# A change to a kernel

A Trainium2 kernel in raw Bass. Each change is traced through the code before it is run; then its result is given, and at the end why.

## The inputs

From the reference program:

~~~python
D_MODEL = 1024
BATCH = 1
SEQ = 256
DEPTH = 1
DEC_BATCH = 8
DEC_SEQ = 8
PAST_LEN = 2048
PAGE_SIZE = 128
D_MIX = D_MODEL
H_A = 4
DK_A = D_MIX // 2 // H_A
DV_A = D_MIX // 2 // H_A
H_B = 4
DV_B = D_MIX // 2 // H_B
DK_B = DV_B // 2
CONV_W = 4
CONV_CH = H_A * (2 * DK_A + DV_A)
CHUNK = 64
N_EXPERTS = 32
TOP_K = 4
D_FF = D_MODEL
SWIGLU_LIMIT = 7.0
SWIGLU_ALPHA = 1.702
MOE_BLOCK = 128
PLE_DIM = 256
EPS = 1e-6
NEG = -1e30
SPLITS = (CONV_CH, H_A * DV_A, H_A, H_A,
          H_B * DK_B, H_B * DK_B, H_B * DV_B, H_B * DV_B, H_B, H_B)
IN_W = sum(SPLITS)
kernel_name = "hymba_gdn_mlstm_moe_ple_step"
~~~

The reference program's inputs, by name, type and shape:

~~~text
x_prompt: float32 [1, 256, 1024]
x_sample: float32 [8, 8, 1024]
p_prompt: float32 [1, 1, 256, 256]
p_sample: float32 [1, 8, 8, 256]
state_conv: float32 [1, 8, 3, 1536]
state_gdn: float32 [1, 8, 4, 128, 128]
state_mlstm_c: float32 [1, 8, 4, 64, 128]
state_mlstm_n: float32 [1, 8, 4, 64]
state_mlstm_m: float32 [1, 8, 4]
norm_attn_g: float32 [1, 1024]
w_in: float32 [1, 1024, 3600]
conv_w: float32 [1, 4, 1536]
gdn_a_log: float32 [1, 4]
gdn_dt_bias: float32 [1, 4]
gdn_norm_g: float32 [1, 128]
mlstm_i_bias: float32 [1, 4]
mlstm_f_bias: float32 [1, 4]
mlstm_norm_g: float32 [1, 512]
w_out: float32 [1, 1024, 1024]
norm_moe_g: float32 [1, 1024]
router_w: float32 [1, 1024, 32]
router_b: float32 [1, 32]
expert_w_gu: float32 [1, 32, 1024, 2048]
expert_b_gu: float32 [1, 32, 2048]
expert_w_down: float32 [1, 32, 1024, 1024]
expert_b_down: float32 [1, 32, 1024]
norm_ple_g: float32 [1, 1024]
ple_gate_w: float32 [1, 1024, 1024]
ple_w: float32 [1, 256, 1024]
final_norm_g: float32 [1024]
~~~

## The kernel

This version passes the check below. Parts that the changes do not touch are left out, as marked.

~~~python
from contextlib import ExitStack
import concourse.bass as bass
from concourse import mybir
F32 = mybir.dt.float32
I32 = mybir.dt.int32
F32R = mybir.dt.float32r
ALU = mybir.AluOpType
ACT = mybir.ActivationFunctionType
AX = mybir.AxisListType.X
P = 128
D = 1024
KD = D // P
# ... lines 13 to 21 left out
NTOK = TP + NSEQ * LS
ROWS = [128, 128, 64]
OFF = [0, 128, 256]
NE = 32
TOPK = 4
# ... lines 27 to 32 stand in the diff
NOV = 24
NB = NE + NOV
SLOTW = 2048
# ... lines 36 to 43 left out
def bc(ap, axis, n):
    v = ap.unsqueeze(axis)
    shape = list(v.shape)
    shape[axis] = n
    return v.to_broadcast(shape)
def build(nc, a, o):
    with ExitStack() as ctx:
        sems = {}
        def sb(name, shape, dt=F32):
            return ctx.enter_context(nc.sbuf_tensor(name, shape, dt))
        def sem(name):
            if name not in sems:
                sems[name] = ctx.enter_context(nc.semaphore(name))
            return sems[name]
        ring = sb("ring", [P, NSLOT * SLOTW])
        X = sb("X", [P, 3, D])
# ... lines 60 to 64 left out
        SC = sb("SC", [P, 16, H * P])
        pT = sb("pT", [P, 2, NTOK])
        ident = sb("ident", [P, P])
        ones = sb("ones", [P, P])
        upto = sb("upto", [P, P])
        upto_s = sb("upto_s", [64, 64])
        before = sb("before", [P, P])
# ... lines 72 to 81 left out
        iota_i = sb("iota_i", [P, SL], I32)
        iota_s = sb("iota_s", [P, SL])
# ... lines 84 to 86 left out
        rbias = sb("rbias", [P, NE])
# ... lines 88 to 104 left out
        nst = sb("nst", [P, 4, 3])
# ... lines 106 to 109 left out
        epsc = sb("epsc", [P, 2])
        bgu = sb("bgu", [P, 16, NE])
# ... lines 112 to 118 stand in the diff
        etabf = sb("etabf", [P, NB])
        etab = sb("etab", [P, NB], I32)
# ... lines 121 to 123 left out
        PB = [ctx.enter_context(nc.psum_tensor(f"bank{i}", [P, 512], F32)) for i in range(8)]
# ... lines 125 to 153 left out
        scf = SC[:, :, :].rearrange("p b x -> p (b x)")
        vexp_m = [scf[0:64, 512 * i:512 * i + 512].rearrange("p (s v) -> p s v", s=4) for i in range(H)]
# ... lines 156 to 158 left out
        def half(i, j):
# ... lines 160 to 179 left out
        M_NUM = scf[:, 7 * 512:7 * 512 + H * 129].rearrange("p (h v) -> p h v", h=H)
# ... lines 181 to 194 left out
        def etake(n):
# ... lines 196 to 198 left out
            return scf[:, e_at - n:e_at]
        SEL = etake(3 * SL).rearrange("p (t s) -> p t s", t=3)
        SELG = etake(3 * P).rearrange("p (t h s) -> p t h s", t=3, h=2)
        SELT = etake(3 * P)
        xrow = etake(512)
        xg = etake(512).rearrange("p (j h s) -> p j h s", j=4, h=2)
        hS = etake(FF)
        gt = etake(KD * SL).rearrange("p (k s) -> p k s", k=KD)
        ut = etake(KD * SL).rearrange("p (k s) -> p k s", k=KD)
        sg = etake(KD * SL).rearrange("p (k s) -> p k s", k=KD)
        act_t = etake(KD * SL).rearrange("p (k s) -> p k s", k=KD)
        yS = etake(512)
        act_l = xg.rearrange("p j h s -> p (j h s)").rearrange("p (k s) -> p k s", k=KD)
        gT = etake(NTOK)
        xT_flat = xT[:, :, :].rearrange("p c t -> p (c t)")
        bdr = xT_flat[:, 0:512]
        xg1 = yS.rearrange("p (j h s) -> p j h s", j=4, h=2)
        tb = [xT_flat[:, 1024 + 768 * i:1024 + 768 * (i + 1)].rearrange("p (j e) -> p j e", j=NOV) for i in range(2)]
# ... lines 217 to 222 stand in the diff
        plw = scf[:, 5888:7936].rearrange("p (k n) -> p k n", k=2)
        lgp = scf[:, 2048:2048 + NTOK]
        ptk = scf[:, 3072:3072 + 3 * PLE].rearrange("p (t d) -> p t d", t=3)
        pw = [Sf[:, D * t:D * t + D] for t in range(3)]
        gsc = [scf[:, 3 * D + 512 * i:3 * D + 512 * (i + 1)] for i in range(2)]
# ... lines 228 to 240 left out
        def load_pair(eng, e, c):
            dst = ring[:, c * SLOTW:(c + 2) * SLOTW]
            src = w_gu[e, :, (FIRST[c] if type(e) is int and e == 0 else c) // 2, :] if c < NGU else w_dn[e, :, (c - NGU) // 2, :]
            eng.dma_start(dst, src).then_inc(sem(f"w_full{c}"), 16)
        def used(b, c):
            if type(b) is int and b == 0:
# ... lines 247 to 262 left out
        LG, POS = 0, 128
        CONSTS = {"consts0": 1, "consts1": 2, "consts2": 3}
# ... lines 265 to 273 stand in the diff
            for t in range(3):
                sp.dma_start(X[0:ROWS[t], t, :], tok_dram(x_in, t)).then_inc(sem(f"x_in{t}"), 16)
            sp.dma_start(srow[0:24, 0:1536], a["state_conv"].rearrange("o b w c -> (o b w) c")).then_inc(sem("rows_in"), 16)
            sp.dma_start(srow[32:64, 0:2048], a["expert_b_gu"].rearrange("o e n -> (o e) n")).then_inc(sem("rows_in"), 16)
            for g, (_, c0) in enumerate(GROUPS):
# ... lines 279 to 292 left out
                if g == 1:
                    sp.wait_ge(sem("consts"), CONSTS["consts1"])
# ... lines 295 to 306 left out
                    sp.dma_start(rbias[:, :], a["router_b"].to_broadcast([P, NE])).then_inc(sem("moe_in"), 16)
# ... lines 308 to 333 left out
            sp.dma_start(o["gdn_s"].rearrange("o s h k v -> k (o s h) v"), S.rearrange("p s h v -> p (s h) v"))\
                .then_inc(sem("S_stored"), 16)
# ... lines 336 to 345 left out
            sp.wait_ge(sem("Cs_done"), 3)
# ... lines 347 to 353 left out
            sp.wait_ge(sem("routed"), ROUTED["tables"])
# ... lines 355 to 383 left out
            sp.wait_ge(sem("S_stored"), 16)
            sp.wait_ge(sem("out"), 16 * (3 + 4))
        @block.gpsimd
        def _(pool):
            n = [0]
            def link(ins):
                n[0] += 1
                ins.then_inc(sem("pool_chain"), 1)
                pool.wait_ge(sem("pool_chain"), n[0])
# ... lines 393 to 395 left out
            def fill(ap, v):
                link(nc.gpsimd.memset(ap, v))
            fill(ident[:], 0.0)
            keep(ident[:], [[-1, P]], 0, 1, 1.0, ALU.not_equal)
            fill(nst[:], 1.0)
            nc.gpsimd.memset(ones[:], 1.0).then_inc(sem("consts"), 1)
            fill(epsc[:, 0:1], EPS)
            fill(epsc[:, 1:2], float(DK) * EPS)
# ... lines 404 to 408 left out
            fill(g16[:], 0.0)
            fill(w16[:, :, 16:32], 0.0)
# ... lines 411 to 416 stand in the diff
                pool.wait_ge(sem(ready), count)
                sh = list(in_.shape)
                e = mhalf[0:sh[0], :] if len(sh) == 2 else None
                nc.gpsimd.tensor_tensor(out, in_, e.to_broadcast(sh), ALU.pow).then_inc(sem(done), 1)
            for t in range(3):
                rsqrt("ms0", t + 1, "rs0", nst[0:ROWS[t], 2, t:t + 1], nst[0:ROWS[t], 1, t:t + 1])
# ... lines 423 to 435 left out
            fill(before[:], 1.0)
            keep(before[:], [[1, P]], -1, -1, 0.0)
# ... lines 438 to 456 left out
                keep(v, [[-2 * s, nb], [0, s]], 0, 1, 0.0)
                keep(v, [[2 * s, nb], [0, s]], s - 1, -1, 0.0)
# ... lines 459 to 465 stand in the diff
                if i >= 2:
                    pool.wait_ge(sem("nrm"), i - 1)
# ... lines 468 to 481 left out
            for t in range(3):
                R = ROWS[t]
                rsqrt("ms", 1 + t, "rs", nst[0:R, 2, t:t + 1], nst[0:R, 1, t:t + 1])
            for i in range(6):
                t = [2, 0, 1, 2, 0, 1][i]
                rsqrt("ms", 4 + i, "rs", nst[0:ROWS[t], 2, t:t + 1], nst[0:ROWS[t], 1, t:t + 1])
        @block.tensor
        def _(pe):
# ... lines 490 to 493 left out
            pe.wait_ge(sem("consts"), CONSTS["consts0"])
# ... lines 495 to 530 left out
            def gate_columns():
                pe.wait_ge(sem("small_in"), 96)
                pe.wait_ge(sem("pcol"), 1)
                pe.wait_ge(sem("consts"), CONSTS["consts1"])
                for i in range(2):
                    for g in range(4):
                        last = mm(PB[0][32 * g:32 * g + 32, 0:NTOK], w16[:, 4 * i + g, :], xT[:, 4 * i + g, :], start=(i == 0), stop=(i == 1),
                                  skip_group_check=True)
# ... lines 539 to 560 left out
            def fill(n):
                for _ in range(n):
                    if filled[0] < limit[0]:
                        project(filled[0] // KD, filled[0] % KD)
                        filled[0] += 1
            def norm_pair(p):
                if p == 0:
                    pe.wait_ge(sem("rows_out"), 2)
                for i in (2 * p, 2 * p + 1):
# ... lines 570 to 572 left out
                    mm(PB[1 + i % 2][:, 0:NTOK], ones[:], SC[:, 4 + i % 2, 0:NTOK], start=True, stop=True).then_inc(sem("nrm"), 1)
# ... lines 574 to 582 left out
            pe.wait_ge(sem("consts"), CONSTS["consts2"])
# ... lines 584 to 603 left out
            def prepare(t):
# ... lines 605 to 607 left out
                mm(PB[0][0:R, 0:4 * R], ones[0:R, 0:R], B_DG[t][0:R, :, 0:R], start=True, stop=True).then_inc(sem("R_ps"), 1)
# ... lines 609 to 699 left out
                        pe.wait_ge(sem("A"), t + 1)
# ... lines 701 to 727 left out
            def router_part(b, c0, c1):
                for i in range(2):
                    for g in range(4):
                        last = mm(PB[b][32 * g:32 * g + 32, c0:c1], rw[:, 4 * i + g, :], xT[:, 4 * i + g, c0:c1], start=(i == 0), stop=(i == 1),
                                  skip_group_check=True)
                last.then_inc(sem("lg_part"), 1)
            def gdn_u(t):
                R = ROWS[t]
                out = PB[1][0:R, :] if t < 2 else PB[3][64:128, :]
                for h in range(H):
                    last = mm(out[:, P * h:P * h + P], B_W[t][0:R, h, 0:R], B_VB[t][0:R, h, :], start=(h == 0), stop=(t == 0),
                              skip_group_check=True)
# ... lines 740 to 793 left out
            def m_scores(t):
                R, tk = ROWS[t], slice(OFF[t], OFF[t] + ROWS[t])
                pe.wait_ge(sem("diag"), DIAG[f"m{t}"])
                mm(PB[C_BANK[t]][0:R, 0:4 * R], ones[0:R, 0:R], M_DG[0:R, :, 0:R], start=True, stop=True).then_inc(sem("C_ps"), 1)
# ... lines 798 to 803 left out
            def m_old_state_sample():
# ... lines 805 to 807 left out
                for q in range(2):
                    for j in range(4):
                        for hh in range(2):
                            for g in range(2):
                                i = 4 * g + j
                                last = mm(PB[1][64 * hh + 32 * g:64 * hh + 32 * g + 32, 129 * q:129 * q + 129],
                                          strip(2 * H + 2 * q + hh, i), Cs[:, i, q, :], start=(j == 0), stop=(j == 3),
                                          skip_group_check=True)
# ... lines 816 to 834 left out
            def m_old_state(t):
                pe.wait_ge(sem("kw"), t + 1)
# ... lines 837 to 841 left out
            def m_update(t):
# ... lines 843 to 847 left out
                last.then_inc(sem("dC_ps"), 1)
            def m_forget_sample():
                pe.wait_ge(sem("fx"), 1)
                mm(PB[6][:, 0:NSEQ * H], ones[0:64, :], fx[:].rearrange("p s h -> p (s h)"), start=True, stop=True)\
                    .then_inc(sem("ft_ps"), 1)
            def m_update_sample(q, hh):
# ... lines 854 to 856 left out
                    last = mm(PB[CS_BANKS[q][n]][:, :], M_KW[32 * n:32 * n + 32, 2 * q + hh, :], vexp_m[2 * q + hh][32 * n:32 * n + 32, :, :],
                              start=(hh == 0), stop=(hh == 1))
# ... lines 859 to 864 stand in the diff
                last.then_inc(sem("dC_ps"), 1)
            def m_turn(t):
# ... lines 867 to 936 left out
            last.then_inc(sem("turned"), 1)
            gdn_state_update(2)
            pe.wait_ge(sem("x1"), 4)
            pe.wait_ge(sem("taken"), TAKEN["pT"])
            turn_rows_x(0, (0, 6))
# ... lines 942 to 947 stand in the diff
                              start=(k == 0), stop=(k == KD - 1), skip_group_check=True)
            last.then_inc(sem("x1_ps"), 1)
# ... lines 950 to 956 left out
            def ple_step(t, n, k):
                ins = mm(PB[PW_BANKS[t][n]][0:ROWS[t], :], pT[:, k, OFF[t]:OFF[t] + ROWS[t]], plw[:, k, 512 * n:512 * n + 512],
                         start=(k == 0), stop=(k == 1))
                if k == 1:
                    ins.then_inc(sem("pw_ps"), 1)
            def ple_sample():
                for k in range(2):
                    for n in range(2):
                        last = mm(PB[5][64 * n:64 * n + 64, :], pT[:, k, 256:320], plw[:, k, 512 * n:512 * n + 512],
                                  start=(k == 0), stop=(k == 1), skip_group_check=True)
                last.then_inc(sem("pw_ps"), 2)
            pe.wait_ge(sem("lg_sb"), 2)
            for t in range(3):
                last = mm(PB[6][0:ROWS[t], LG + NE * t:LG + NE * t + NE], lgp[:, OFF[t]:OFF[t] + ROWS[t]], stack[:, :], start=True, stop=True)
            last.then_inc(sem("lg_ps"), 1)
# ... lines 972 to 991 stand in the diff
                    for h in range(2):
                        last = mm(PB[7][SL * h:SL * h + SL, :], SEL[:, t, :], XS[:, t, 512 * h:512 * h + 512],
                                  start=(t == 0), stop=(t == 2), skip_group_check=True)
                last.then_inc(sem("xrow_ps"), 1)
            def turn_rows(b):
                pe.wait_ge(sem("xrow"), b + 1)
                for j in range(4):
                    last = turn(PB[7][:, P * j:P * j + P], xrow[:, spread(j, 2)], ident[:, :])
                last.then_inc(sem("xg_ps"), 1)
            def turn_select(b, bank):
                pe.wait_ge(sem("selg"), b + 1)
                for t in range(3):
                    last = turn(PB[bank][:, P * t:P * t + P], SELG[:, t, :, :].rearrange("p h s -> p (h s)"), ident[:, :])
# ... lines 1005 to 1012 stand in the diff
                if i:
                    pe.wait_ge(sem("xrow"), 1)
                else:
                    pe.wait_ge(sem("taken"), TAKEN["half"])
                for j in (2 * i, 2 * i + 1):
                    last = turn(PB[2 if i else 7][:, P * j:P * j + P], xrow[:, spread(j, 2)], ident[:, :])
                last.then_inc(sem("xg_ps" if i else "turned"), 1)
            def scatter(b, bias=False, pw=0):
# ... lines 1021 to 1026 left out
                for t in Y_ORDER:
                    for d in range(2 if t == 2 else 1):
                        for h in range(2):
                            r = (h + d) % 2
                            out = PB[Y_BANKS[t][h]]
                            if t < 2:
                                last = mm(out[:, :], SELT[SL * h:SL * h + SL, P * t:P * t + P], yS[SL * h:SL * h + SL, :],
                                          start=True, stop=not bias, skip_group_check=bias)
                            else:
                                last = mm(out[64 * r:64 * r + 64, 0:256], SELT[SL * h:SL * h + SL, 256:320],
                                          yS[SL * h:SL * h + SL, 256 * r:256 * r + 256], start=True, stop=not bias, skip_group_check=True)
                    if not bias:
                        last.then_inc(sem("x2_ps"), 1)
            def bias_rows():
                pe.wait_ge(sem("moe_in"), 112)
                for t in Y_ORDER:
                    for h in range(2):
                        out = PB[Y_BANKS[t][h]]
                        if t < 2:
                            g = 2 * t + h
                            last = mm(out[:, :], gT[NE * g:NE * g + NE, P * t:P * t + P], bdr[NE * g:NE * g + NE, :],
                                      start=False, stop=True, skip_group_check=True)
                        else:
                            for r in range(2):
                                g = 2 * r + h
                                last = mm(out[64 * r:64 * r + 64, 0:256], gT[NE * g:NE * g + NE, 256:320],
# ... lines 1053 to 1064 left out
            def down_chunk(b, c, at, hid):
# ... lines 1066 to 1068 left out
                for kk in range(2):
                    for h in range(2):
                        last = mm(PB[4][SL * h:SL * h + SL, :], hid[:, 2 * (c - NGU) + kk, :], w[:, D * kk + 512 * h:D * kk + 512 * h + 512],
                                  start=(c == NGU and kk == 0), stop=(c == NCK - 1 and kk == 1), skip_group_check=True)
                last.then_inc(sem("w_used"), 1)
            def turn_hidden(b):
                pe.wait_ge(sem("hS"), b + 1)
                if not (type(b) is int and b == 0):
# ... lines 1077 to 1084 left out
            def turn_gates():
# ... lines 1086 to 1089 left out
                last.then_inc(sem("turned"), 1)
            def expert(b, bias=False, ple=None, pw=0):
                pe.wait_ge(sem("xg"), b + 1)
                for c in range(NGU):
                    up_chunk(b, c, xg)
                    if c == 3:
                        scatter(b - 2, bias, pw)
                        if bias:
                            bias_rows()
                    if c == 5:
                        gather(b + 1, 2)
                pe.wait_ge(sem("x2"), 6 * (b - 1) + 7)
                down(b - 1)
                if ple:
                    for k in range(2):
                        ple_step(*ple, k)
                turn_rows(b + 1)
# ... lines 1107 to 1117 stand in the diff
            turn_half(1)
            up_chunk(0, 2, xg)
            up_chunk(0, 3, xg)
# ... lines 1121 to 1123 left out
            up_chunk(0, 5, xg)
            turn_rows(1)
# ... lines 1126 to 1131 stand in the diff
            up_chunk(1, 0, xg1)
            up_chunk(1, 1, xg1)
# ... lines 1134 to 1143 left out
            for b in range(2, BIAS_AT + 1):
                expert(b, b == BIAS_AT, PW_AT.get(b), PW_DONE.get(b, 0))
            rest = pe.value_load(ntot[0:1, 0:1], min_val=NE - 2, max_val=NB - 3)
            with pe.Fori(0, rest - BIAS_AT) as i:
                expert(i + BIAS_AT + 1)
# ... lines 1149 to 1161 left out
            def sum_slots(t, start, stop):
                for h in range(2):
                    last = mm(PB[SUMB[t][h]][0:ROWS[t], :], SELT[SL * h:SL * h + SL, OFF[t]:OFF[t] + ROWS[t]],
                              yS[SL * h:SL * h + SL, :], start=start, stop=stop, skip_group_check=True)
# ... lines 1166 to 1208 left out
        def _(act):
            A = nc.scalar.activation
            n = [0]
            def link(ins):
                n[0] += 1
                ins.then_inc(sem("act_chain"), 1)
                act.wait_ge(sem("act_chain"), n[0])
# ... lines 1216 to 1224 left out
            act.wait_ge(sem("consts"), CONSTS["consts0"])
# ... lines 1226 to 1230 left out
            A(pcol[:, :], PB[0][:, 0:77], ACT.Copy).then_inc(sem("pcol"), 1)
# ... lines 1232 to 1236 left out
            A(bgu[:].rearrange("p c e -> p (c e)"), PB[2][:, :], ACT.Copy).then_inc(sem("rows_out"), 1)
# ... lines 1238 to 1240 left out
            A(beta[:], g16[:, :, 4:8], ACT.Exp, scale=-1.0).then_inc(sem("expg"), 1)
            A(coef[:, 0:4], bc16[:, 0:4], ACT.Exp).then_inc(sem("expg"), 1)
# ... lines 1243 to 1285 left out
            def roots(p):
                for i in (2 * p, 2 * p + 1):
# ... lines 1288 to 1291 left out
                    A(SC[:, 2 + i % 2, 0:NTOK], PB[1 + i % 2][:, 0:NTOK], ACT.Sqrt, bias=epsc[:, 1:2] if q else epsc[:, 0:1],
                      scale=float(DK) if q else 1.0).then_inc(sem("nrm_out"), 1)
            def decay(t):
                R = ROWS[t]
                act.wait_ge(sem("edarg"), t + 1)
                A(B_ED[t][0:R, :, 0:R], B_ED[t][0:R, :, 0:R], ACT.Exp).then_inc(sem("ed"), 1)
            for j in range(LATE):
# ... lines 1299 to 1305 left out
                if j == 22:
                    act.wait_ge(sem("strips"), 1)
                    A(strip_rows(0), qkv[:, 0:H, 256:320].rearrange("p h (s i) -> p h s i", i=LS), ACT.Copy)
                    A(strip_rows(2 * H), qm[:, :, 256:320].rearrange("p h (s i) -> p h s i", i=LS), ACT.Copy).then_inc(sem("strips"), 1)
# ... lines 1310 to 1320 left out
                if j == 3:
                    act.wait_ge(sem("exarg"), 1)
                    A(ex[:].rearrange("p t g -> p (t g)"), ex[:].rearrange("p t g -> p (t g)"), ACT.Exp).then_inc(sem("expx"), 1)
                    act.wait_ge(sem("cum"), 1)
                    A(egx[:].rearrange("p s g -> p (s g)"), PB[0][:, 64:128], ACT.Exp).then_inc(sem("expx"), 1)
                if j == 13:
                    act.wait_ge(sem("silu"), NCH)
                    act.wait_ge(sem("conv"), NCH)
                    for c in range(3):
                        act.wait_ge(sem("cnewT"), 4 * c + 4)
                        A(crow[0:27, 512 * c:512 * c + 512], PB[3 + c][0:27, :], ACT.Copy).then_inc(sem("crow"), 4)
            def ps(b, R, w):
                return PB[b][0:R, :].rearrange("p (h x) -> p h x", h=H)[:, :, 0:w]
            def take_weights(t):
                act.wait_ge(sem("wT_ps"), t)
                if t == 1:
                    A(B_WT[1][:, :, :], ps(2, P, P), ACT.Copy, scale=-1.0).then_inc(sem("wT"), 1)
                else:
                    A(strip_rows(H), ps(2, P, 64).rearrange("p h (s i) -> p h s i", i=LS), ACT.Copy, scale=-1.0).then_inc(sem("wT"), 1)
            def take_values(t):
# ... lines 1341 to 1346 left out
                A(B_VN[t][0:R, :, :], src, ACT.Copy).then_inc(sem("vnew"), 1)
            def take_scores(t):
                R = ROWS[t]
                act.wait_ge(sem("sT_ps"), t + 1)
                A(M_ST[0:R, :, 0:R], ps(5, R, R), ACT.Copy).then_inc(sem("sT"), 1)
            def decay_scores(t):
                R = ROWS[t]
                act.wait_ge(sem("marg"), t + 1)
                A(ms[0:R, t, EINT:EMT + 1, :], ms[0:R, t, EINT:EMT + 1, :], ACT.Exp).then_inc(sem("mexp"), 1)
                A(M_P[0:R, :, 0:R], M_P[0:R, :, 0:R], ACT.Exp).then_inc(sem("pexp"), 1)
            def decay_weights(t):
                R = ROWS[t]
                act.wait_ge(sem("warg"), t + 1)
                A(ms[0:R, t, WL:FT + 1, :], ms[0:R, t, WL:FT + 1, :], ACT.Exp).then_inc(sem("wexp"), 1)
# ... lines 1361 to 1363 left out
            A(Sp, ps(3, P, P), ACT.Copy).then_inc(sem("Sp_done"), 1)
# ... lines 1365 to 1369 left out
            act.wait_ge(sem("dC_ps"), 1)
            A(Cp, PB[4][:, 0:258].rearrange("p (q v) -> p q v", q=2), ACT.Copy).then_inc(sem("Cp_done"), 1)
# ... lines 1372 to 1381 left out
            for h in range(H):
                for s in range(NSEQ):
                    last = A(S[:, s, h, :], S[:, s, h, :], ACT.Copy, scale=egx[:, s, h:h + 1])
# ... lines 1385 to 1387 left out
            for q in range(2):
                for s in range(NSEQ):
                    last = A(Cs[:, s, q, :], Cs[:, s, q, :], ACT.Copy, scale=ftp[:, s, q:q + 1])
                last.then_inc(sem("decayed"), 1)
            junk = scf[:, 4480:5504]
            act.wait_ge(sem("mixT_ps"), 6)
            for t in range(3):
# ... lines 1395 to 1398 left out
                if t == 0:
                    act.wait_ge(sem("turned"), TURNED["pT_ps"])
                    for k in range(2):
                        last = A(pT[:, k, :], PB[PT_BANKS[k]][:, 0:NTOK], ACT.Copy)
                    last.then_inc(sem("taken"), 1)
            act.wait_ge(sem("dS_ps"), 2 + H)
            for t in range(3):
                A(XS[0:ROWS[t], t, :], X[0:ROWS[t], t, :], ACT.Copy).then_inc(sem("XN"), 1)
            def ple_out(t, n):
                R = ROWS[t]
# ... lines 1409 to 1417 stand in the diff
            def take_hidden(b):
                act.wait_ge(sem("w_used"), used(b, NGU - 1))
                A(hS[:, 0:512], PB[0][:, :], ACT.Copy)
                A(hS[:, 512:1024], PB[1][:, :], ACT.Copy).then_inc(sem("hS"), 1)
            def take_select(b, bank):
                act.wait_ge(sem("selT_ps"), b + 1)
                A(SELT, PB[bank][:, 0:3 * P], ACT.Copy).then_inc(sem("selT"), 1)
            def take_y(b):
                act.wait_ge(sem("w_used"), used(b + 1, NCK - 1))
                A(yS, PB[4][:, :], ACT.Copy).then_inc(sem("yS"), 1)
# ... lines 1428 to 1430 left out
            def expert(b):
                gate(b - 1)
                take_rows(b + 1)
                take_hidden(b)
                take_y(b - 1)
                take_select(b - 1, 5)
# ... lines 1437 to 1448 stand in the diff
            take_hidden(1)
            take_y(0)
            take_select(0, 6)
            for b in range(2, 7):
                expert(b)
# ... lines 1454 to 1456 left out
            with act.Fori(0, rest - 6) as i:
                expert(i + 7)
# ... lines 1459 to 1468 left out
            A(yS, PB[4][:, :], ACT.Copy).then_inc(sem("yS"), 1)
# ... lines 1470 to 1474 left out
            for i in range(6):
# ... lines 1476 to 1482 left out
                A(gsc[i % 2][0:R, :], PB[SUMB[t][m]][r0:r0 + R, :], ACT.Sigmoid, scale=nst[0:R, 2, t:t + 1]).then_inc(sem("gate"), 1)
# ... lines 1484 to 1486 left out
                if i >= 4:
                    act.wait_ge(sem("x3"), i + 1)
                    A(XS[:, 1, 512 * m:512 * m + 512], X[:, 1, 512 * m:512 * m + 512], ACT.Square, scale=1.0 / 32.0,
                      accum_out=nst[:, 0, m:m + 1]).then_inc(sem("ss"), 1)
        @block.vector
        def _(dve):
            V = nc.vector
            n = [0]
            def link(ins):
                n[0] += 1
                ins.then_inc(sem("dve_chain"), 1)
                dve.wait_ge(sem("dve_chain"), n[0])
            def tell(ins, name, by=1):
                ins.then_inc(sem(name), by)
# ... lines 1501 to 1510 left out
            def xT_out(nth, t, gain, banks):
                R = ROWS[t]
                for hb in range(2):
                    dve.wait_ge(sem("xsT"), 6 * nth + 2 * t + hb + 1)
                    src = PB[banks[hb]][:, :].rearrange("p (k x) -> p k x", k=4)[:, :, 0:R]
                    tell(V.tensor_tensor(xT[:, 4 * hb:4 * hb + 4, OFF[t]:OFF[t] + R], src,
                                         bc(pcol[:, gain + 4 * hb:gain + 4 * hb + 4], 2, R), ALU.mult), "xT")
# ... lines 1518 to 1521 left out
            dve.wait_ge(sem("consts"), CONSTS["consts0"])
# ... lines 1523 to 1547 left out
            dve.wait_ge(sem("consts"), CONSTS["consts2"])
# ... lines 1549 to 1623 left out
                tell(V.tensor_tensor(B_A[t][0:R, :, 0:R], ps(5, R), bc(beta[0:R, t, :], 2, R), ALU.mult), "A")
# ... lines 1625 to 1805 left out
            def m_state(t):
# ... lines 1807 to 1811 left out
                dve.wait_ge(sem("dC_ps"), 2)
                tell(V.tensor_tensor(Cp, Cp, src, ALU.add), "Cp_done")
            def m_spread(q):
                for hh in range(2):
                    ins = V.tensor_tensor(vexp_m[2 * q + hh][:, :, :], bc(va[2][0:64, 2 * q + hh, 0:DK], 1, 4), bc(inds4[:, :], 2, DK), ALU.mult)
# ... lines 1817 to 1830 stand in the diff
            m_max(0)
            gdn_out(0)
# ... lines 1833 to 1888 left out
            xT_out(1, 0, 8, (0, 6))
# ... lines 1890 to 1892 left out
            xT_out(1, 1, 8, (0, 6))
            mean_square(5, 1)
            m_spread(1)
            dve.wait_ge(sem("x1_ps"), 5)
# ... lines 1897 to 1946 stand in the diff
                tell(V.tensor_tensor(rows, PB[7][:, :].rearrange("p (j h s) -> p j h s", j=4, h=2),
                                     bc(gmoe[:, :, :].rearrange("p h j -> p j h"), 3, SL), ALU.mult), "xg")
            def take_half(i):
                if i:
                    dve.wait_ge(sem("xg_ps"), 1)
                else:
                    dve.wait_ge(sem("turned"), TURNED["half_xg"])
                tell(V.tensor_tensor(xg[:, 2 * i:2 * i + 2, :, :],
                                     PB[2 if i else 7][:, 256 * i:256 * i + 256].rearrange("p (j h s) -> p j h s", j=2, h=2),
                                     bc(gmoe[:, :, 2 * i:2 * i + 2].rearrange("p h j -> p j h"), 3, SL), ALU.mult), "xg" if i else "routed")
            def select_gated(b):
# ... lines 1958 to 1964 stand in the diff
                R = ROWS[t]
                dve.wait_ge(sem("x2_ps"), 3 * b + Y_ORDER.index(t) + 4)
# ... lines 1967 to 1976 left out
            def hidden(b, out):
                e = b if type(b) is int else dve.value_load(etab[0:1, bass.ds(b, 1)], min_val=0, max_val=NE - 1)
                def biased(dst, h, c0):
                    for i in range(2):
                        ins = V.tensor_tensor(dst[:, 4 * i:4 * i + 4, :],
                                              PB[2 + i][:, :].rearrange("p (k h s) -> p k h s", k=4, h=2)[:, :, h, :],
                                              bgu[:, c0 + 4 * i:c0 + 4 * i + 4, bass.ds(e, 1)].to_broadcast([P, 4, SL]), ALU.add)
# ... lines 1984 to 1999 left out
            def expert(b, age):
                select(b + 1)
                if age >= 1:
                    hidden(b - 1, act_t)
                    select_gated(b - 1)
                    if age >= 2:
                        for t in Y_ORDER:
                            add_y(b - 2, t)
# ... lines 2008 to 2026 stand in the diff
                link(V.scalar_tensor_tensor(nov, cnt, float(SL * k), nov, ALU.is_gt, ALU.add))
            link(V.tensor_tensor_scan(cum, ones[:, 0:NE], nov, 0.0, ALU.mult, ALU.add))
            link(V.tensor_tensor(first, cum, nov, ALU.subtract))
            link(V.tensor_scalar(ntotf[:, 0:1], cum[:, NE - 1:NE], float(NE - 2), None, ALU.add))
            V.tensor_copy(ntot[:], ntotf[:])
            ej, fj, sj = tj
            link(V.tensor_tensor(tb[0], bc(iota_s[:, 0:NOV], 2, NE), bc(cum, 1, NOV), ALU.is_ge))
            link(V.tensor_reduce(ej, tb[0], AX, ALU.add))
            link(V.tensor_tensor(tb[0], bc(iota_s[:, 0:NE], 1, NOV), bc(ej, 2, NE), ALU.is_equal))
            link(V.tensor_tensor(tb[1], tb[0], bc(first, 1, NOV), ALU.mult))
            link(V.tensor_reduce(fj, tb[1], AX, ALU.add))
            link(V.tensor_tensor(sj, iota_s[:, 0:NOV], fj, ALU.subtract))
            link(V.tensor_scalar(sj, sj, float(SL), float(SL), ALU.mult, ALU.add))
            take_half(1)
            for t in range(3):
                for src, dst in ((posb, posb), (gateb, gateb)):
                    link(V.tensor_tensor(tb[1], tb[0], bc(src[:, t, 0:NE], 1, NOV), ALU.mult))
                    link(V.tensor_reduce(dst[:, t, NE:NB], tb[1], AX, ALU.add))
                link(V.tensor_tensor(posb[:, t, NE:NB], posb[:, t, NE:NB], sj, ALU.subtract))
                if t == 1:
                    take_gathered(1, xg1)
            V.tensor_copy(etabf[:, 0:NE], iota_s[:, 0:NE])
            link(V.tensor_scalar(etabf[:, NE:NB], ej, float(NE - 1), None, ALU.min))
            tell(V.tensor_copy(etab[:], etabf[:]), "routed")
            dve.wait_ge(sem("routed"), ROUTED["tables"])
            expert(1, 1)
            rest = dve.value_load(ntot[0:1, 0:1], min_val=NE - 2, max_val=NB - 3)
            with dve.Fori(0, rest - 1) as i:
                expert(i + 2, 2)
# ... lines 2056 to 2130 left out
~~~

## The check

Each version is built for the chip and then run in the instruction-level simulator with its race detector on. The run must end, and the outputs must be finite and agree with the reference within bounds. A version can fail by a data race, a semaphore race, a deadlock, NaN or inf, wrong values, a read of memory that it has not written, or a refusal by the build. The simulator fills memory that was never written with NaN and refuses most reads of bytes that still belong to an earlier tile.

## Change 1, to the kernel above

~~~diff
--- before.py
+++ after.py
@@ -27,6 +27,8 @@
 PLE = 256
 EPS = 1e-6
 NEG = -1e30
+FLOOR = -2.0 ** 127
+PICKED = 2.0 ** 127
 LIMIT = 7.0
 ALPHA = 1.702
 SL = 64
@@ -112,7 +114,8 @@
         w16 = sb("w16", [P, KD, 32])
         stack = sb("stack", [P, 32])
         rw = sb("rw", [P, KD, NE])
-        lg = sb("lg", [P, 3, NE])
+        lg = sb("lg", [P, 3, TOPK + NE])
+        iota_1 = sb("iota_1", [P, SL])
         posb = sb("posb", [P, 3, NB])
         gateb = sb("gateb", [P, 3, NB])
         gate4 = sb("gate4", [P, 3, 4, NE])
@@ -217,6 +220,8 @@
         t3 = [scf[:, 4752 + 96 * i:4752 + 96 * i + 3 * NE].rearrange("p (t e) -> p t e", t=3) for i in range(6)]
         t1 = [scf[:, 4544 + 32 * i:4544 + 32 * i + NE] for i in range(4)]
         tj = [scf[:, 4672 + NOV * i:4672 + NOV * (i + 1)] for i in range(3)]
+        msum = scf[:, 4752:4752 + 9 * NE].rearrange("p (a x) -> p a x", a=3)[:, :, 0:NE]
+        picked = scf[:, 5136:5136 + 3 * (TOPK + NE)].rearrange("p (t e) -> p t e", t=3)
         top = scf[:, 4480:4480 + 24].rearrange("p (t x) -> p t x", t=3)
         c4 = scf[:, 4516:4519]
         c5 = scf[:, 4520:4523]
@@ -265,9 +270,9 @@
         LAST_ORDER = (2, 0, 1)
         Y_ORDER = (0, 2, 1)
         Y_BANKS = [(5, 6), (3, 4), (2, 7)]
-        ROUTED = {"larg": 1, "member": 2, "gates": 3, "half": 4, "tables": 5}
+        ROUTED = {"member": 1, "sums": 2, "half": 3, "larg": 4, "tables": 5}
         TURNED = {"pT_ps": 1, "pos_ps": 2, "half_ps": 3, "half_xg": 4, "gT_ps": 5}
-        TAKEN = {"pT": 1, "lexp": 2, "half": 3, "gT": 4}
+        TAKEN = {"pT": 1, "half": 2, "lexp": 3, "gT": 4}
         block = ctx.enter_context(nc.Block())
         @block.sync
         def _(sp):
@@ -411,6 +416,7 @@
             fill(gcb[:], 0.0)
             fill(gto[:], 0.0)
             fill(lg[:], 0.0)
+            fill(lg[:, :, 0:TOPK], FLOOR)
             fill(XS[64:128, 2, :], 0.0)
             nc.gpsimd.memset(ms[:], 0.0).then_inc(sem("consts"), 1)
             def rsqrt(ready, count, done, out, in_):
@@ -459,7 +465,8 @@
             link(nc.gpsimd.tensor_copy(lvl[64:128, 0:6, 0:64], lvl[64:128, 0:6, 64:128]))
             link(nc.gpsimd.tensor_tensor(identc, ident[:, 0:64], ident[:, 64:128], ALU.add))
             link(nc.gpsimd.iota(iota_i[:], [[1, SL]], base=0, channel_multiplier=0))
-            nc.gpsimd.tensor_copy(iota_s[:], iota_i[:]).then_inc(sem("consts"), 1)
+            link(nc.gpsimd.tensor_copy(iota_s[:], iota_i[:]))
+            nc.gpsimd.tensor_scalar(iota_1[:], iota_s[:], 1.0, None, ALU.add).then_inc(sem("consts"), 1)
             order = [4, 5, 6, 7, 0, 1, 2, 3]
             for i, c in enumerate(order):
                 pool.wait_ge(sem("silu"), i + 1)
@@ -859,6 +866,7 @@
                 if hh == 1:
                     last.then_inc(sem("dC_ps"), 1)
             def m_sums_sample():
+                pe.wait_ge(sem("kw"), 3)
                 for i in range(4):
                     last = mm(PB[3][:, NTOK + NSEQ * (i // 2):NTOK + NSEQ * (i // 2) + NSEQ], M_KW[0:64, i, :], inds[:, :],
                               start=(i % 2 == 0), stop=(i % 2 == 1), skip_group_check=True)
@@ -942,6 +950,7 @@
             gdn_state_update(3)
             pe.wait_ge(sem("xT"), 8)
             turn_rows_x(1, (0, 6))
+            m_sums_sample()
             for k in range(KD):
                 for n in range(2):
                     last = mm(PB[7][64 * n:64 * n + 64, :], xT[:, k, 256:320], wo[:, k, 512 * n:512 * n + 512],
@@ -972,20 +981,12 @@
             m_update_sample(0, 1)
             m_update_sample(1, 0)
             m_update_sample(1, 1)
-            m_sums_sample()
             pe.wait_ge(sem("routed"), ROUTED["member"])
-            mem = t3[0]
-            mm(PB[6][:, POS + NE:POS + 4 * NE], ones[:, :], bc(mem[:, 0, :], 1, 3), start=True, stop=False, skip_group_check=True)
-            mm(PB[6][:, POS:POS + NE], before[:, :], mem[:, 0, :], start=False, stop=True, skip_group_check=True)
-            mm(PB[6][:, POS + NE:POS + 2 * NE], before[:, :], mem[:, 1, :], start=False, stop=True, skip_group_check=True)
-            mm(PB[6][:, POS + 2 * NE:POS + 4 * NE], ones[:, :], bc(mem[:, 1, :], 1, 2), start=False, stop=False, skip_group_check=True)
-            mm(PB[6][:, POS + 2 * NE:POS + 3 * NE], before[0:64, :], mem[0:64, 2, :], start=False, stop=True, skip_group_check=True)
-            mm(PB[6][:, POS + 3 * NE:POS + 4 * NE], ones[0:64, :], mem[0:64, 2, :], start=False, stop=True, skip_group_check=True)\
-                .then_inc(sem("turned"), 1)
-            pe.wait_ge(sem("Cs_done"), 1)
-            ple_step(0, 0, 0)
+            mm(PB[6][:, POS:POS + 3 * NE], before[:, :], t3[0], start=True, stop=False, skip_group_check=True)
+            pe.wait_ge(sem("routed"), ROUTED["sums"])
+            mm(PB[6][:, POS + NE:POS + 4 * NE], ones[:, :], msum, start=False, stop=True, skip_group_check=True).then_inc(sem("turned"), 1)
             def gather(b, age=0):
-                pe.wait_ge(sem("sel"), b + 1)
+                pe.wait_ge(sem("sel"), b + 3)
                 if age >= 2:
                     pe.wait_ge(sem("x2"), 6 * (b - 2) + 5)
                 for t in range(3):
@@ -1005,8 +1006,10 @@
                 last.then_inc(sem("selT_ps"), 1)
             def gather_half(i):
                 for t in range(3):
+                    if i == 0:
+                        pe.wait_ge(sem("sel"), t + 1)
                     for h in range(2):
-                        last = mm(PB[2 if i else 7][SL * h:SL * h + SL, 256 * i:256 * i + 256], SEL[:, t, :],
+                        last = mm(PB[6 if i else 7][SL * h:SL * h + SL, 256 * i:256 * i + 256], SEL[:, t, :],
                                   XS[:, t, 512 * h + 256 * i:512 * h + 256 * i + 256], start=(t == 0), stop=(t == 2), skip_group_check=True)
                 last.then_inc(sem("xrow_ps" if i else "turned"), 1)
             def turn_half(i):
@@ -1107,11 +1110,10 @@
                 turn_select(b - 1, 5)
                 turn_hidden(b)
             pe.wait_ge(sem("XN"), 3)
-            pe.wait_ge(sem("sel"), 1)
             gather_half(0)
             gather_half(1)
             turn_half(0)
-            pe.wait_ge(sem("Cs_done"), 3)
+            pe.wait_ge(sem("Cs_done"), 2)
             pe.wait_ge(sem("routed"), ROUTED["half"])
             up_chunk(0, 0, xg)
             up_chunk(0, 1, xg)
@@ -1126,6 +1128,8 @@
             turn_gates()
             up_chunk(0, 6, xg)
             up_chunk(0, 7, xg)
+            pe.wait_ge(sem("Cs_done"), 3)
+            ple_step(0, 0, 0)
             ple_step(0, 0, 1)
             pe.wait_ge(sem("hS"), 1)
             pe.wait_ge(sem("xg"), 2)
@@ -1409,9 +1413,6 @@
                 act.wait_ge(sem("pw_ps"), 2 * t + n + 1)
                 r0 = 64 * n if t == 2 else 0
                 A(pw[t][0:R, 512 * n:512 * n + 512], PB[PW_BANKS[t][n]][r0:r0 + R, :], ACT.Copy).then_inc(sem("pw"), 1)
-            act.wait_ge(sem("routed"), ROUTED["larg"])
-            A(t3[1][:, :, :], t3[1][:, :, :], ACT.Exp).then_inc(sem("taken"), 1)
-            act.wait_ge(sem("S_stored"), 16)
             def take_rows(b):
                 act.wait_ge(sem("xrow_ps"), b + 1)
                 A(xrow, PB[7][:, :], ACT.Copy).then_inc(sem("xrow"), 1)
@@ -1437,12 +1438,15 @@
             act.wait_ge(sem("turned"), TURNED["half_ps"])
             A(xrow[:, 0:256], PB[7][:, 0:256], ACT.Copy).then_inc(sem("taken"), 1)
             act.wait_ge(sem("xrow_ps"), 1)
-            A(xrow[:, 256:512], PB[2][:, 256:512], ACT.Copy).then_inc(sem("xrow"), 1)
+            A(xrow[:, 256:512], PB[6][:, 256:512], ACT.Copy).then_inc(sem("xrow"), 1)
+            act.wait_ge(sem("routed"), ROUTED["larg"])
+            A(t3[3][:, :, :], t3[3][:, :, :], ACT.Exp).then_inc(sem("taken"), 1)
             take_rows(1)
             act.wait_ge(sem("turned"), TURNED["gT_ps"])
             A(gT[:, :], PB[2][:, 0:NTOK], ACT.Copy).then_inc(sem("taken"), 1)
             A(nT[:, :], PB[2][0:2 * NSEQ, NTOK:NTOK + P], ACT.Copy).then_inc(sem("n_turned"), 1)
             take_hidden(0)
+            act.wait_ge(sem("S_stored"), 16)
             ple_out(0, 0)
             gate(0)
             take_rows(2)
@@ -1817,14 +1821,14 @@
                 tell(ins, "vx")
             def m_add(q):
                 dve.wait_ge(sem("decayed"), H + q + 1)
-                dve.wait_ge(sem("dC_ps"), 3 + q)
+                dve.wait_ge(sem("dC_ps"), 4 + q)
                 for n in range(2):
                     ins = V.tensor_tensor(Cs[:, 4 * n:4 * n + 4, q, 0:DK], Cs[:, 4 * n:4 * n + 4, q, 0:DK],
                                           PB[CS_BANKS[q][n]][:, :].rearrange("p (s v) -> p s v", s=4), ALU.add)
                 tell(ins, "Cs_done")
             def m_add_sums():
                 dve.wait_ge(sem("decayed"), H + 2)
-                dve.wait_ge(sem("dC_ps"), 5)
+                dve.wait_ge(sem("dC_ps"), 3)
                 tell(V.tensor_tensor(nrow[:, :, :], Cs[:, :, :, DK],
                                      PB[3][:, NTOK:NTOK + 2 * NSEQ].rearrange("p (q s) -> p s q", q=2), ALU.add), "Cs_done")
             m_diag(0)
@@ -1897,50 +1901,46 @@
             for m2 in range(2):
                 dst = X[0:64, 2, 512 * m2:512 * m2 + 512]
                 tell(V.tensor_tensor(dst, dst, PB[7][64 * m2:64 * m2 + 64, :], ALU.add), "x1")
+            xT_out(1, 2, 8, (0, 6))
             dve.wait_ge(sem("lg_part"), 1)
             tell(V.tensor_copy(lgp[:, 0:256], PB[3][:, 0:256]), "lg_sb")
-            xT_out(1, 2, 8, (0, 6))
             dve.wait_ge(sem("lg_part"), 2)
             tell(V.tensor_copy(lgp[:, 256:NTOK], PB[6][:, 256:NTOK]), "lg_sb")
             mean_square(6, 2)
             dve.wait_ge(sem("moe_in"), 48)
             dve.wait_ge(sem("rs"), 3)
             dve.wait_ge(sem("lg_ps"), 1)
+            M_, E_ = t3[0], t3[3]
+            V.memset(M_[64:128, 2, :], 0.0)
             for t in range(3):
                 R = ROWS[t]
-                ins = V.scalar_tensor_tensor(lg[0:R, t, :], PB[6][0:R, LG + NE * t:LG + NE * t + NE], nst[0:R, 2, t:t + 1], rbias[0:R, :],
-                                             ALU.mult, ALU.add)
+                ins = V.scalar_tensor_tensor(lg[0:R, t, TOPK:TOPK + NE], PB[6][0:R, LG + NE * t:LG + NE * t + NE], nst[0:R, 2, t:t + 1],
+                                             rbias[0:R, :], ALU.mult, ALU.add)
             link(ins)
             for t in range(3):
                 ins = V.max(top[:, t, :], lg[:, t, :])
             link(ins)
-            M_, E_, GT, EQ, INC = t3[0], t3[1], t3[2], t3[3], t3[4]
-            V.tensor_tensor(GT, lg[:], bc(top[:, :, 3], 2, NE), ALU.is_gt)
-            V.tensor_tensor(EQ, lg[:], bc(top[:, :, 3], 2, NE), ALU.is_equal)
-            tell(V.tensor_tensor(E_, lg[:], bc(top[:, :, 0], 2, NE), ALU.subtract), "routed")
-            dve.wait_ge(sem("routed"), ROUTED["larg"])
+            link(V.memset(top[:, :, TOPK:8], FLOOR))
             for t in range(3):
-                ins = V.tensor_tensor_scan(INC[:, t, :], ones[:, 0:NE], EQ[:, t, :], 0.0, ALU.mult, ALU.add)
-            link(V.tensor_reduce(c4, GT, AX, ALU.add))
-            link(V.tensor_scalar(c4, c4, -1.0, float(TOPK), ALU.mult, ALU.add))
-            link(V.tensor_tensor(INC, INC, bc(c4, 2, NE), ALU.is_le))
-            link(V.tensor_tensor(EQ, EQ, INC, ALU.mult))
-            tell(V.tensor_tensor(M_, GT, EQ, ALU.add), "routed")
-            m_add(0)
+                ins = V.match_replace(picked[:, t, :], top[:, t, :], lg[:, t, :], PICKED)
+            link(ins)
+            V.tensor_scalar(M_[:, 0:2, :], picked[:, 0:2, TOPK:TOPK + NE], PICKED, None, ALU.is_equal)
+            tell(V.tensor_scalar(M_[0:64, 2, :], picked[0:64, 2, TOPK:TOPK + NE], PICKED, None, ALU.is_equal), "routed")
             dve.wait_ge(sem("routed"), ROUTED["member"])
+            link(V.tensor_tensor(msum[:, 1, :], M_[:, 0, :], M_[:, 1, :], ALU.add))
+            tell(V.tensor_tensor(msum[:, 2, :], msum[:, 1, :], M_[:, 2, :], ALU.add), "routed")
             dve.wait_ge(sem("turned"), TURNED["pos_ps"])
-            link(V.scalar_tensor_tensor(posb[:, 0:2, 0:NE], PB[6][:, POS:POS + 2 * NE].rearrange("p (t e) -> p t e", t=2), 1.0, M_[:, 0:2, :],
+            link(V.scalar_tensor_tensor(posb[:, :, 0:NE], PB[6][:, POS:POS + 3 * NE].rearrange("p (t e) -> p t e", t=3), 1.0, M_,
                                         ALU.add, ALU.mult))
-            link(V.scalar_tensor_tensor(posb[0:64, 2, 0:NE], PB[6][0:64, POS + 2 * NE:POS + 3 * NE], 1.0, M_[0:64, 2, :], ALU.add, ALU.mult))
-            link(V.memset(posb[64:128, 2, 0:NE], 0.0))
-            link(V.tensor_scalar(posb[:, :, 0:NE], posb[:, :, 0:NE], -1.0, None, ALU.add))
             cnt, nov, cum, first = t1[0], t1[1], t1[2], t1[3]
             def select(b):
                 if not (type(b) is int and b == 0):
                     dve.wait_ge(sem("xrow_ps"), b)
                 for t in range(3):
-                    ins = V.tensor_scalar(SEL[:, t, :], iota_s[:], posb[:, t, bass.ds(b, 1)], nst[:, 2, t:t + 1],
+                    ins = V.tensor_scalar(SEL[:, t, :], iota_1[:], posb[:, t, bass.ds(b, 1)], nst[:, 2, t:t + 1],
                                           ALU.is_equal, ALU.mult)
+                    if type(b) is int and b == 0 and t < 2:
+                        tell(ins, "sel")
                 tell(ins, "sel")
             def take_gathered(b, rows=xg):
                 dve.wait_ge(sem("xg_ps"), b + 1)
@@ -1958,7 +1958,7 @@
                 if not (type(b) is int and b == 0):
                     dve.wait_ge(sem("selT_ps"), b)
                 for t in range(3):
-                    ins = V.tensor_scalar(SELG[:, t, :, :], bc(iota_s[:], 1, 2), posb[:, t, bass.ds(b, 1)], gateb[:, t, bass.ds(b, 1)],
+                    ins = V.tensor_scalar(SELG[:, t, :, :], bc(iota_1[:], 1, 2), posb[:, t, bass.ds(b, 1)], gateb[:, t, bass.ds(b, 1)],
                                           ALU.is_equal, ALU.mult)
                 tell(ins, "selg")
             def add_y(b, t):
@@ -2008,19 +2008,20 @@
                     take_gathered(b + 1)
             V.nop().then_inc(sem("x2"), 7)
             V.nop().then_inc(sem("x2_ps"), 3)
-            dve.wait_ge(sem("dC_ps"), 4)
+            V.tensor_copy(cnt, PB[6][:, POS + 3 * NE:POS + 4 * NE])
+            dve.wait_ge(sem("dC_ps"), 5)
             select(0)
-            link(V.tensor_copy(cnt, PB[6][:, POS + 3 * NE:POS + 4 * NE]))
+            m_add(0)
+            m_add(1)
+            take_half(0)
+            tell(V.tensor_tensor(E_, lg[:, :, TOPK:TOPK + NE], bc(top[:, :, 0], 2, NE), ALU.subtract), "routed")
+            m_add_sums()
+            expert(0, 0)
             dve.wait_ge(sem("taken"), TAKEN["lexp"])
             link(V.tensor_tensor(E_, E_, M_, ALU.mult))
             link(V.tensor_reduce(c5, E_, AX, ALU.add))
             link(V.reciprocal(c5, c5))
-            tell(V.tensor_tensor(gateb[:, :, 0:NE], E_, bc(c5, 2, NE), ALU.mult), "routed")
-            dve.wait_ge(sem("routed"), ROUTED["gates"])
-            m_add(1)
-            m_add_sums()
-            take_half(0)
-            expert(0, 0)
+            link(V.tensor_tensor(gateb[:, :, 0:NE], E_, bc(c5, 2, NE), ALU.mult))
             tell(V.tensor_copy(gate4[:, :, :, :], bc(gateb[:, :, 0:NE], 2, 4)), "gate4")
             link(V.tensor_scalar(nov, cnt, float(SL), None, ALU.is_gt))
             for k in range(2, -(-NTOK // SL)):
~~~

### Trace

1. Hunks in diff order.
   - Constants FLOOR and PICKED are added.
   - `lg` grows to 3 x 36 columns, and `iota_1` is new.
   - `msum` and `picked` are views of `scf`.
   - ROUTED and TAKEN are renumbered.
   - Pool fills the pads of `lg` and builds `iota_1`.
   - `m_sums_sample` waits on `kw` and moves before the PB[7] matmuls.
   - The position matmuls in PB[6] are rewritten with `msum`.
   - `gather` waits for `b + 3`. `gather_half(1)` moves from PB[2] to PB[6].
   - `Cs_done` waits and `ple_step(0, 0, 0)` move.
   - ACT moves its Exp (now on `t3[3]`) and the `S_stored` wait.
   - `dC_ps` thresholds are changed.
   - DVE picks by `match_replace`. `posb` becomes one-based. The softmax of the gates moves behind `expert(0, 0)`.

2. Constants. 2**127 is finite in fp32. The fill of `lg` with 0.0 is linked before the FLOOR fill, so columns 0..3 end as FLOOR and 4..35 as 0.0. DVE writes only `lg[0:R, t, TOPK:TOPK + NE]`, so for t=2 partitions 64..127 keep zeros in 4..35. `iota_s` is linked before `iota_1` reads it, and the `consts` increment moves to the `iota_1` instruction, so its count is unchanged.

3. Scratch. `msum` takes columns 4752..4783, 4848..4879 and 4944..4975: M_ tile 0, then the start of `t3[1]` and of `t3[2]`. `E_` is 5040..5135 and `picked` 5136..5243. None of these overlap. Does the early memset of M_ meet ACT's `junk` at 4480..5503? The `rs` wait of 3 follows Pool's work on `mean_square`, which consumes ACT's sums. Where `etake` places its tiles is left out, so overlap with those cannot be settled.

4. Selection. `V.max` gives eight values. `top[:, :, TOPK:8]` then becomes FLOOR, and `match_replace` marks the four largest logits plus pads. Only columns 4..35 are compared with PICKED. A repeated FLOOR can hit only pads. M_ is 0/1 with four ones per real token. For t=2 the second compare writes `M_[0:64, 2, :]`, while `V.memset(M_[64:128, 2, :], 0.0)` sets the rest. All of M_ is written, and in partitions 64..127 of tile 2 it is all zero.

5. Positions. The first matmul, `start=True`, covers 128..223 of PB[6] with `before`. The second, without start, covers 160..255 with `ones` and `msum`.
   - Tile 1 receives M0, tile 2 receives M0+M1, and the count columns 224..255 receive M0+M1+M2.
   - The count columns have clear bits. By the Trainium skill's PSUM page the first matmul clears the bank's bits over the quadrants it writes, so the second overwrites there and adds elsewhere.
   - `routed` 2 follows both sums, the first of which is linked.

6. One-based positions. `posb` is (rank + 1) * M_, 0 where unpicked, compared with 1..64. For overflow slots, 0 - sj is negative because sj is at least 64 when idle, and a picked rank maps to 1..64. `select` and `select_gated` both use `iota_1`. The change is consistent.

7. `sel`. `select(0)` increments at t=0, 1 and 2, giving 3, and `select(1)` gives 4. `gather(1)` waits 4 and `gather(2)` waits 5. `gather_half(0)` waits 1, 2, 3. DVE copies `cnt` out of PB[6] before `select(0)`, and `gather_half(1)` writes PB[6] only after `sel` is 3, so that bank has no DVE reader left. ACT reads PB[6] after `xrow_ps` 1.

8. `dC_ps`. Two updates come first, then sums = 3, q=0 = 4, q=1 = 5. `m_add_sums` waits 3, `m_add(0)` waits 4, `m_add(1)` waits 5. These match. `m_sums_sample` touches PB[3] at 320..335. The later copy of PB[3][:, 0:256] follows `x1_ps` from later PE matmuls. The banks of `gdn_state_update` are left out, so an earlier PB[3] reader cannot be judged.

9. Cycle across engines? DVE: routed 1 member, 2 sums, 3 `take_half(0)`, 4 `larg`. ACT: taken 2 after `turned` 3, then the `xrow` half, then the wait for routed 4. PE's `turn_half(0)` needs only taken 2 and gives turned 4, which frees `take_half(0)`. `expert(0, 0)` needs `xrow_ps` 1, already given. Taken 3 follows routed 4. No cycle. PE's `Cs_done` 3 comes from `m_add_sums`, before `expert(0, 0)` on DVE. ACT's `S_stored` wait still precedes `ple_out(0, 0)`, the first `pw` write shown.

10. Gates, with the value of M_ from step 4. The lines are `E_ = lg[:, :, TOPK:...] - top[:, :, 0]` on all partitions, Exp on all, then `E_ * M_`, `tensor_reduce(c5, E_)`, `reciprocal(c5, c5)` and `gateb = E_ * c5`. What do partitions 64..127 of tile 2 hold?
    - lg is 0 and top[0] is 0, so E_ is 0 and Exp gives 1.
    - M_ is 0 there, so E_ becomes 0 and c5 sums 32 zeros to 0.
    - `reciprocal` of 0 is inf, then 0 * inf is NaN.

11. Was this so before? The removed code set `EQ` from `lg == top[3]`, all ones on the idle zero rows. `INC <= c4` with c4 = 4 kept four of them. M_ there was 1 for four experts, the sum was 4, and the gates were a finite 0.25. Only `posb[64:128, 2]` was zeroed. The change zeroes M_ itself, and no printed line restores the denominator or limits the reciprocal to `0:R`.

12. How far does it go? `gateb[64:128, 2, 0:32]` is NaN. `gate4` copies it. The tables multiply it by `tb[0]`, so `gateb[:, 2, NE:NB]` also turns NaN there. `select_gated` forms 0 * NaN = NaN in `SELG`. `turn_select` passes SELG with all 128 partitions through TensorE against `ident`. The Trainium skill's TensorE page describes the transpose as a matmul with identity. Even if elements pass through unmixed, the inf and NaN already exist in `c5` and `gateb`.

13. Weighing. Thresholds, positions and bank moves are consistent as far as the printed lines show. The open points are the `etake` layout and the gdn banks, both possible only. The zero denominator is certain on every schedule and input, since the idle half of tile 2 always exists. The forecast is inf followed by NaN in the gate computation.

Verdict before the run: it produces NaN or inf (chance of passing: 13 in 100).

### Result

The version produced NaN or inf.

~~~text
NonfiniteError: SC has 2048 nonfinite elements, 16.666666666666664%
~~~

## Trying a fix

Step 10's fault: 64 idle partitions of tile 2, each inf in `c5` read through `bc(c5, 2, NE)`, give the message's 2048 in `SC`, one sixth of 128 x 3 x 32. A nonzero floor under `c5` keeps M_ zeroed for `msum`.

~~~diff
--- before.py
+++ after.py
@@ -2021,4 +2021,5 @@
             link(V.tensor_tensor(E_, E_, M_, ALU.mult))
             link(V.tensor_reduce(c5, E_, AX, ALU.add))
+            link(V.tensor_scalar(c5, c5, EPS, None, ALU.max))
             link(V.reciprocal(c5, c5))
             link(V.tensor_tensor(gateb[:, :, 0:NE], E_, bc(c5, 2, NE), ALU.mult))
~~~

An idle row's sum becomes EPS, its reciprocal is finite, and 0 times it gives gates of 0, so `gateb`, `gate4` and `SELG` stay finite. A real row holds its own maximum, whose Exp is 1, so the floor leaves it alone. The added instruction is linked and moves no printed threshold. What remains is a second fault behind the first, in the moved banks or in the scratch that `E_` now holds across `expert(0, 0)`. Chance of passing: 80 in 100.

The patched version passed the check.

The run confirms that the floor under `c5` removes the nonfinite values, and that no second fault showed in the moved banks or in the scratch that holds `E_`; the patched version was not run on a chip. The patch cures the fault: idle gates become 0. It gives up no part of the change, and no other printed place needs the same mend.

## Why change 1 failed

The rule comes from the code and its arithmetic: a sum that is inverted must be nonzero on every partition whose inverse is read afterwards, padding included. A later multiplication by a zero member cannot help, since 0 x inf is NaN.

Before the change, the four tied members that the idle rows kept gave their sum a nonzero value. That protection was a side effect of the selection, not a bound on the denominator.

The trace in hindsight. Step 10 decided it, and step 11 rightly found why the older code was finite. Step 12's path through the transpose was not needed for the verdict, and the run stopped before it. Steps 3 and 8 left the `etake` layout and the `gdn_state_update` banks open on left-out lines. The patched version keeps both unchanged and passed, so the check found no fault there; step 9's finding of no cycle also stands.

To carry over. When a membership mask is newly zeroed on padded rows, follow those rows into each sum that is later inverted, and check that the denominator stays nonzero on every partition whose inverse is read afterwards.
